# Choice of the half of a paired weight buffer that each work item reads

A Trainium2 kernel in Tile, reviewed for correctness before it was run.

## The reference

~~~python
import jax, jax.numpy as jnp
from jax import lax
import numpy as np
D_MODEL = 2048
BATCH = 1
SEQ = 256
DEPTH = 1
PLE_DIM = 256
D_CONV = D_MODEL // 2
CONV_K = 3
D_REC = D_MODEL // 2
HG_HEAD_DIM = 128
HG_HEADS = D_REC // HG_HEAD_DIM
HG_VDIM = D_REC // HG_HEADS
CHUNK = 64
EPS = 1e-6
LB_FLOOR = 1e-30
IN_SPLITS = [D_CONV, D_CONV, D_CONV, D_CONV,
             D_REC, D_REC, D_REC, D_REC,
             D_MODEL, D_MODEL]
IN_COLS = sum(IN_SPLITS)
kernel_name = "hybrid_shortconv_hgrn2_gated_merge"
def rmsnorm(x, g):
    xf = x.astype(jnp.float32)
    y = xf * lax.rsqrt(jnp.mean(xf * xf, axis=-1, keepdims=True) + EPS)
    return (y * g.astype(jnp.float32)).astype(x.dtype)
def causal_dwconv3(u, w):
    up = jnp.pad(u, ((0, 0), (CONV_K - 1, 0), (0, 0)))
    s = u.shape[1]
    return up[:, 0:s] * w[0] + up[:, 1:s + 1] * w[1] + up[:, 2:s + 2] * w[2]
def hgrn2_chunked(q, k, v, log_f):
    bn, sn, h, kd = q.shape
    vd = v.shape[-1]
    n = sn // CHUNK
    def to_chunks(t):
        return t.reshape(bn, n, CHUNK, h, t.shape[-1]).transpose(1, 0, 3, 2, 4)
    qc, kc, vc, fc = to_chunks(q), to_chunks(k), to_chunks(v), to_chunks(log_f)
    causal = jnp.tril(jnp.ones((CHUNK, CHUNK), dtype=bool))[:, :, None]
    causal_f = causal.astype(jnp.float32)
    def step(state, inp):
        qn, kn, vn, fn = inp
        b = jnp.cumsum(fn, axis=2)
        inter = jnp.einsum('bhtk,bhkv->bhtv', qn * jnp.exp(b), state)
        diff = b[:, :, :, None, :] - b[:, :, None, :, :]
        decay = jnp.exp(jnp.where(causal, diff, 0.0)) * causal_f
        a = jnp.einsum('bhtk,bhtsk,bhsk->bhts', qn, decay, kn)
        o = inter + jnp.einsum('bhts,bhsv->bhtv', a, vn)
        b_last = b[:, :, -1:, :]
        state = (jnp.exp(b_last[:, :, 0, :])[..., None] * state
                 + jnp.einsum('bhsk,bhsv->bhkv', kn * jnp.exp(b_last - b), vn))
        return state, o
    s0 = jnp.zeros((bn, h, kd, vd), jnp.float32)
    _, o = lax.scan(step, s0, (qc, kc, vc, fc))
    return o.transpose(1, 0, 3, 2, 4).reshape(bn, sn, h, vd)
def setup_inputs(seed: int = 0) -> dict:
    key = jax.random.key(seed)
    ks = jax.random.split(key, 16)
    f32 = jnp.float32
    nrm = lambda k, shp: jax.random.normal(k, shp, f32)
    return {
        "x": nrm(ks[0], (BATCH, SEQ, D_MODEL)),
        "p": nrm(ks[1], (DEPTH, BATCH, SEQ, PLE_DIM)),
        "norm_mix_g": 1.0 + 0.02 * nrm(ks[2], (DEPTH, D_MODEL)),
        "w_in": nrm(ks[3], (DEPTH, D_MODEL, IN_COLS)) * D_MODEL ** -0.5,
        "conv_w": nrm(ks[4], (DEPTH, CONV_K, D_CONV)) * CONV_K ** -0.5,
        "lb_param": 0.1 * nrm(ks[5], (DEPTH, D_REC)),
        "hg_norm_g": 1.0 + 0.02 * nrm(ks[6], (DEPTH, D_REC)),
        "w_a_out": nrm(ks[7], (DEPTH, D_CONV, D_MODEL)) * D_CONV ** -0.5,
        "w_b_out": nrm(ks[8], (DEPTH, D_REC, D_MODEL)) * D_REC ** -0.5,
        "w_o": nrm(ks[9], (DEPTH, D_MODEL, D_MODEL)) * D_MODEL ** -0.5,
        "ple_norm_g": 1.0 + 0.02 * nrm(ks[10], (DEPTH, D_MODEL)),
        "w_ple_gate": nrm(ks[11], (DEPTH, D_MODEL, D_MODEL)) * D_MODEL ** -0.5,
        "w_ple_proj": nrm(ks[12], (DEPTH, PLE_DIM, D_MODEL)) * PLE_DIM ** -0.5,
        "final_norm_g": 1.0 + 0.02 * nrm(ks[13], (D_MODEL,)),
    }
def reference(x, p, norm_mix_g, w_in, conv_w, lb_param, hg_norm_g, w_a_out, w_b_out,
              w_o, ple_norm_g, w_ple_gate, w_ple_proj, final_norm_g):
    dt = x.dtype
    bn, sn, _ = x.shape
    lb_sm = jax.nn.softmax(lb_param.astype(jnp.float32), axis=0)
    lb_all = jnp.cumsum(lb_sm, axis=0) - lb_sm[0]
    split_idx = [int(s) for s in np.cumsum(IN_SPLITS)[:-1]]
    for i in range(DEPTH):
        h = rmsnorm(x, norm_mix_g[i])
        u = h @ w_in[i]
        c_g, b_g, xa, za, q, fl, iv, og, ga, gb = jnp.split(u, split_idx, axis=-1)
        ya = b_g * causal_dwconv3(c_g * xa, conv_w[i]) * jax.nn.silu(za)
        lb = jnp.clip(lb_all[i], 0.0, 1.0 - 1e-6)
        flf = fl.astype(jnp.float32)
        log_f = jnp.logaddexp(jnp.log(jnp.maximum(lb, LB_FLOOR)),
                              jnp.log1p(-lb) + jax.nn.log_sigmoid(flf))
        kk = (1.0 - lb) * jax.nn.sigmoid(-flf)
        hshape = (bn, sn, HG_HEADS, HG_HEAD_DIM)
        o = hgrn2_chunked(jax.nn.silu(q.astype(jnp.float32)).reshape(hshape),
                          kk.reshape(hshape),
                          iv.astype(jnp.float32).reshape(bn, sn, HG_HEADS, HG_VDIM),
                          log_f.reshape(hshape))
        o = o * lax.rsqrt(jnp.mean(o * o, axis=-1, keepdims=True) + EPS)
        o = o.reshape(bn, sn, D_REC) * hg_norm_g[i].astype(jnp.float32)
        yb = o.astype(dt) * jax.nn.silu(og)
        m = jax.nn.sigmoid(ga) * (ya @ w_a_out[i]) + jax.nn.sigmoid(gb) * (yb @ w_b_out[i])
        x = x + m @ w_o[i]
        gate = jax.nn.sigmoid(rmsnorm(x, ple_norm_g[i]) @ w_ple_gate[i])
        x = x + gate * (p[i] @ w_ple_proj[i])
    return rmsnorm(x, final_norm_g)
_drawn_inputs = setup_inputs
def setup_inputs(seed=0):
    import zlib
    import numpy as np
    out = dict(_drawn_inputs(seed))
    spreads = {}
    factors = {'norm_mix_g': 4.066,
     'hg_norm_g': 64.0,
     'ple_norm_g': 64.0,
     'final_norm_g': 7.689,
     'p': 8.0,
     'w_ple_gate': 8.0,
     'w_ple_proj': 8.0}
    for name, (base, spread) in spreads.items():
        noise = np.random.default_rng([zlib.crc32(name.encode()), seed]).standard_normal(out[name].shape)
        drawn = base * np.exp(spread * noise) if base else spread * noise
        out[name] = __import__('jax').numpy.asarray(drawn.astype(out[name].dtype))
    for name, factor in factors.items():
        out[name] = (out[name] * factor).astype(out[name].dtype)
    return out
~~~

## The kernel before

This version gave wrong values:

~~~text
output 0 (1, 256, 2048): relative error 1.388e+00 (under 2e-2 is asked for); farthest at (0, 101, 1806): -34.032569885253906 for 24.492387771606445
~~~

Parts that the change does not touch are left out, as marked.

~~~python
from contextlib import ExitStack
import numpy as np
import concourse.bass as bass
import concourse.tile as tile
from concourse import mybir
from concourse._compat import with_exitstack
F32 = mybir.dt.float32
F32R = mybir.dt.float32r
AF = mybir.ActivationFunctionType
ALU = mybir.AluOpType
PSUM = bass.MemoryType.PSUM
P = 128
T = 256
NT = T // P
D = 2048
KT = D // P
DC = 1024
DR = 1024
NH = 8
CW = 512
PLE = 256
EPS = 1e-6
WARM = 8
LB_FLOOR = 1e-30
LB_MAX = 1.0 - 1e-6
SCAN = 64
LEVELS = [32, 16, 8, 4]
SEVEN = [(6,), (0, 2, 4, 6), (0, 2, 4, 6), (0, 2, 4, 6)]
NARROW, Q = len(LEVELS), 32
_FIELD = {"c": 0, "b": 2, "xa": 4, "za": 6, "q": 8, "f": 10, "iv": 12, "og": 14, "ga": 16, "gb": 20}
IN_ORDER = [(n, j) for j in range(2) for n in ("f", "q", "iv", "og", "c", "xa", "za", "b")]
IN_ORDER += [(n, j) for j in range(4) for n in ("ga", "gb")]
PRM_GMIX, PRM_GPLE, PRM_GHG, PRM_LB, PRM_CONV = 0, 16, 32, 40, 48
PRM_N = 72
PAD_CONST, PAD_SMALL = 8, 64
@with_exitstack
def hybrid_kernel(ctx, tc, xT, x, pT, prm, gfin, masks, w_in, w_a, w_b, w_o, w_pg, w_pp, out):
    nc = tc.nc
    const = ctx.enter_context(tc.tile_pool(name="const", bufs=1))
    wp = ctx.enter_context(tc.tile_pool(name="wp", bufs=1))
    small = ctx.enter_context(tc.tile_pool(name="small", bufs=1))
    ps = ctx.enter_context(tc.tile_pool(name="ps", bufs=1, space=PSUM))
    big = ctx.enter_context(tc.tile_pool(name="big", bufs=1))
    dram = ctx.enter_context(tc.tile_pool(name="dram", bufs=1, space=bass.MemoryType.DRAM))
    pools, closers = {}, {}
    def open_pool(name, side):
        closers[name] = ExitStack()
        pools[name] = closers[name].enter_context(
            tc.tile_pool(name=name, bufs=1, side=side, reuse_waits="tile")
        )
    def close_pool(name):
        closers.pop(name).close()
        del pools[name]
    open_pool("branch", "right")
    open_pool("tmp1", "right")
    state = {"tmp": "tmp1"}
    uid = [0]
    def nm(s):
        uid[0] += 1
        return f"{s}_{uid[0]}"
    def t4(tag="t4", bufs=None):
        bufs = bufs or {"tmp1": 8, "tmp2": 3, "tmp3": 5}[state["tmp"]]
        return pools[state["tmp"]].tile([P, 1024], F32, tag=tag, bufs=bufs, name=nm(tag))
    def bank(tag):
        return ps.tile([P, CW], F32, tag=tag, bufs=4, name=nm(tag))
    def sc(n, tag="sc", bufs=12):
        return small.tile([P, n], F32, tag=tag, bufs=bufs, name=nm(tag))
    loaded = {}
    parts = {}
    sums = {}
    groups = [("PP", j, w_pp, j, "pT") for j in range(4)]
    for n, (kind, j) in enumerate(IN_ORDER):
        groups.append((kind, j, w_in, n, "hT"))
        if kind == "gb":
            groups.append(("A", j, w_a, j, "yaT"))
            groups.append(("B", j, w_b, j, "ybT"))
    groups += [("O", j, w_o, j, "mT") for j in range(4)]
    groups += [("PG", j, w_pg, j, "x1T") for j in range(4)]
    items = []
    for gi, (kind, j, w, g, op) in enumerate(groups):
        if kind == "gb":
            continue
        for c in range(w.shape[2]):
            it = {"gi": gi, "kind": kind, "j": j, "c": c, "last": c == w.shape[2] - 1}
            if kind != "ga":
                key = ("PP", j // 2) if kind == "PP" else (gi, c // 2)
                items.append(dict(it, w=(w, g, c), raw=key, slot=len(items) % 2))
            elif c in SEVEN[j]:
                items.append(dict(it, kind="S", w=(w, g, c), raw=(gi, c)))
            else:
                for n in range(2):
                    items.append(
                        dict(it, kind="C", n=n, w=(w, g + n, c), raw=(gi, c), slot=n, last=it["last"] and n == 1)
                    )
    def raw_of(pos):
        it = items[pos]
        if it["raw"] not in loaded:
            if it["kind"] == "S":
                t = pools["st"].tile([P, 2, 2 * CW], F32, tag="sraw", bufs=2, name=nm("sraw"))
            else:
                t = wp.tile([P, 2, 2 * CW], F32, tag="raw", bufs=3, name=nm("raw"))
            loaded[it["raw"]] = t
        return loaded[it["raw"]]
    def load(pos):
        it = items[pos]
        if it["raw"] not in loaded:
            raw, (w, g, c) = raw_of(pos), it["w"]
            if it["kind"] in ("S", "C"):
                for n in range(2):
                    nc.sync.dma_start(out=raw[:, n, :], in_=w[g + n, :, c, :])
            elif pos < APART:
                for i in range(2):
                    w, g, c = items[pos + i]["w"]
                    nc.sync.dma_start(out=raw[:, i, :], in_=w[g, :, c, :])
            else:
                nc.sync.dma_start(out=raw, in_=w[g, :, c : c + 2, :])
    def pair_of(pool, n, tags=("whi", "wlo"), width=2 * CW):
        return tuple(pool.tile([P, width], F32R, tag=tag, bufs=n, name=nm(tag)) for tag in tags)
    def cut(hi, lo, src):
        a = nc.scalar.activation(out=hi, in_=src, func=AF.Copy)
        v = nc.vector.tensor_tensor(out=lo, in0=src, in1=hi.bitcast(F32), op=ALU.subtract)
        state["splits"] = (a.ins, v.ins)
    def split(pos, halves=(0, 1)):
        it = items[pos]
        load(pos)
        src = raw_of(pos)[:, it.get("slot", 0), :]
        if pos not in parts:
            spare = pos >= gate and (pos - gate) % 10 >= 4
            parts[pos] = pair_of(pools["late"], 6) if spare else pair_of(wp, 4)
        hi, lo = parts[pos]
        s = slice(halves[0] * CW, (halves[-1] + 1) * CW)
        cut(hi[:, s], lo[:, s], src[:, s])
    def combine_weights(pos):
        st = pools["st"]
        raw = raw_of(pos).rearrange("p n (k c) -> p (n k) c", k=2)
        b22 = pair_of(st, 1, ("bhi", "blo"), CW)
        cut(b22[0], b22[1], raw[:, 3, :])
        nc.vector.tensor_tensor(out=raw[:, 0::2], in0=raw[:, 2:4], in1=raw[:, 0::2], op=ALU.subtract)
        nc.vector.tensor_tensor(out=raw[:, 3], in0=raw[:, 3], in1=raw[:, 0], op=ALU.subtract)
        nc.vector.tensor_tensor(out=raw[:, 1], in0=raw[:, 1], in1=raw[:, 3], op=ALU.subtract)
        ts = []
        for i in range(2):
            hi, lo = pair_of(st, 3, ("thi", "tlo"))
            cut(*(v.rearrange("p (n c) -> p n c", n=2) for v in (hi, lo)), raw[:, i::2])
            ts += [(hi[:, n * CW : (n + 1) * CW], lo[:, n * CW : (n + 1) * CW]) for n in range(2)]
        sums[pos] = (b22, *ts)
    last_group = len(items) - w_pg.shape[2]
    gate = len(items) - 4 * w_pg.shape[2]
    parked = next(n for n, it in enumerate(items) if it["kind"] == "A" and it["j"] == 3)
    begun = next(n for n, it in enumerate(items) if it["kind"] == "C" and it["c"] == 3 and it["n"] == 1)
    LEAD, AHEAD = 3, 4
    FIRST = 4
    TOKENS, NORM = FIRST + 6, FIRST + 10
    APART = 16
    prm_t = const.tile([P, PRM_N], F32, name="prm_t")
    praw = pools["tmp1"].tile([P, 1024], F32, tag="X", bufs=4, name="praw")[:, : 2 * T]
    pop = pools["tmp1"].tile([P, 1024], F32R, tag="X", bufs=4, name="pop")
    pop = pop.rearrange("p (w k t) -> p w k t", w=2, k=2)
    state["pT"] = (pop[:, 0], pop[:, 1])
    xraw = [t4() for _ in range(4)]
    def load_x(k, n):
        nc.sync.dma_start(
            out=xraw[k // 4].rearrange("p (k t) -> p k t", k=4)[:, k % 4 : k % 4 + n, :], in_=xT[:, k : k + n, :]
        )
    def load_half(pos, i, eng):
        w, g, c = items[pos]["w"]
        s = slice(i * CW, (i + 1) * CW)
        eng.dma_start(out=raw_of(pos)[:, pos % 2, s], in_=w[g, :, c, s])
    load_half(0, 0, nc.scalar)
    for k in range(2):
        nc.sync.dma_start(out=praw[:, k * T : (k + 1) * T], in_=pT[:, k, :])
    load_half(0, 1, nc.scalar)
    for i in range(2):
        load_half(1, i, nc.sync)
    nc.sync.dma_start(out=prm_t, in_=prm)
    for c in (2, 3):
        for i in range(2):
            load_half(c, i, nc.sync)
    for c in (0, 1):
        for i in range(2):
            load_half(FIRST + c, i, nc.sync)
        load_x(2 * c, 2)
    load_x(4, 2)
    load_x(6, 2)
    if PAD_CONST:
        nc.gpsimd.memset(const.tile([P, PAD_CONST], F32, name="pad"), 0.0)
    if PAD_SMALL:
        nc.gpsimd.memset(small.tile([P, PAD_SMALL], F32, name="pad_small"), 0.0)
    mhalf = const.tile([P, 8], F32, name="mhalf")
    nc.gpsimd.memset(mhalf, -0.5)
    nc.scalar.activation(out=sc(8, "table", 1), in_=mhalf, func=AF.Exp)
    carry = const.tile([P, T], F32, name="carry")
    nc.gpsimd.memset(carry, 1.0)
    nc.gpsimd.memset(carry.rearrange("p (n c) -> p n c", c=SCAN)[:, :, 0:1], 0.0)
    near_m = const.tile([P, NARROW, Q], mybir.dt.int32, name="near_m")
    full_m = const.tile([P, 4, P], mybir.dt.int32, name="full_m")
    pw_d = dram.tile([P, 4, 2 * CW], F32, name="pw_d")
    def gain(base, k):
        return prm_t[:, base + k : base + k + 1]
    def operand(pool, tag, n):
        return tuple(pool.tile([P, n, T], F32R, tag=tag + x, bufs=1, name=nm(tag + x)) for x in "hl")
    def put(op, k, src, scale=None):
        hi, lo = op[0][:, k, :], op[1][:, k, :]
        if scale is None:
            nc.scalar.activation(out=hi, in_=src, func=AF.Copy)
            nc.vector.tensor_tensor(out=lo, in0=src, in1=hi.bitcast(F32), op=ALU.subtract)
        else:
            nc.scalar.activation(out=hi, in_=src, func=AF.Identity, scale=scale)
            nc.vector.scalar_tensor_tensor(
                out=lo, in0=src, scalar=scale, in1=hi.bitcast(F32), op0=ALU.mult, op1=ALU.subtract
            )
    def rsqrt_of(ss, n, width, tag):
        v = sc(n, tag + "v", 2)
        nc.vector.tensor_scalar(
            out=v, in0=ss, scalar1=1.0 / width, scalar2=EPS, op0=ALU.mult, op1=ALU.add
        )
        r = sc(n, tag + "r", 2)
        nc.gpsimd.tensor_tensor(out=r, in0=v, in1=mhalf[:, :n], op=ALU.pow)
        return r
    def blocks(ap):
        return ap.rearrange("p (c b e) -> p c b e", b=4, e=32)
    def spread(ap, t):
        return ap.rearrange("p (b c t e) -> p t c b e", b=4, c=4, t=NT)[:, t]
    def to_dram(src, tag, bufs):
        d = dram.tile([P, 4, T], F32, tag=tag, bufs=bufs, name=nm(tag))
        to = d.rearrange("(b i) a x -> a i b x", b=4)
        for a in range(4):
            nc.sync.dma_start(out=to[a], in_=src[32 * a : 32 * a + 32, :].rearrange("i (b x) -> i b x", b=4))
        return d
    def square_turn(dst, src):
        nc.vector.transpose(
            out=dst.rearrange("p (k a e) -> p a k e", a=4, e=32), in_=src.rearrange("p (a k e) -> p a k e", a=4, e=32)
        )
    def turned(src, lag, dst=None):
        d = to_dram(src, "turn", 3)
        yield
        nc.sync.dma_start(out=src, in_=d.rearrange("p a x -> p (a x)"))
        for _ in range(lag):
            yield
        dst = t4() if dst is None else dst
        square_turn(dst, src)
        return dst
    def scaled(psum, dst, turn=False):
        for t in range(NT):
            nc.scalar.activation(
                out=spread(dst, t) if turn else dst[:, t * CW : (t + 1) * CW],
                in_=blocks(psum[t]) if turn else psum[t], func=AF.Identity,
                scale=state["rstd1"][:, t : t + 1],
            )
    def sig(psum, dst):
        for t in range(NT):
            nc.scalar.activation(
                out=dst[:, t * CW : (t + 1) * CW], in_=psum[t], func=AF.Sigmoid,
                scale=state["rstd1"][:, t : t + 1],
            )
    def times(psum, other, dst):
        for t in range(NT):
            s = slice(t * CW, (t + 1) * CW)
            nc.vector.scalar_tensor_tensor(
                out=dst[:, s], in0=psum[t], scalar=state["rstd1_2"][:, t : t + 1], in1=other[:, s],
                op0=ALU.mult, op1=ALU.mult,
            )
    def plain_times(psum, other, dst):
        for t in range(NT):
            nc.vector.tensor_tensor(
                out=spread(dst, t), in0=blocks(psum[t]), in1=blocks(other[:, t * CW : (t + 1) * CW]), op=ALU.mult
            )
    def segments(ap):
        return ap.rearrange("p (h k s c) -> p h k s c", h=4, k=2, c=SCAN)
    def ep_f(j, psum):
        fl = t4()
        scaled(psum, fl, True)
        sn = yield from turned(fl, 4)
        sg = t4()
        nc.scalar.activation(out=sg, in_=sn, func=AF.Sigmoid)
        yield
        nc.scalar.activation(out=sn, in_=sn, func=AF.Sigmoid, scale=-1.0)
        kT = t4("kT", 1)
        one, low = (state[n][:, j * 4 : j * 4 + 4] for n in ("oml", "lbm"))
        for h in range(4):
            s = slice(h * T, (h + 1) * T)
            nc.vector.tensor_scalar(
                out=sg[:, s], in0=sg[:, s], scalar1=one[:, h : h + 1], scalar2=low[:, h : h + 1],
                op0=ALU.mult, op1=ALU.add,
            )
        yield
        for h in range(4):
# ... lines 288 to 336 left out
    def hgrn(j):
        kT, qT, b, tot, v, og = (state[n, j] for n in ("kT", "qT", "b", "tot", "v", "og"))
        tmp = pools["tmp1"]
        a = tmp.tile([P, 2, 4, P], F32, tag="a", bufs=1, name=nm("a"))
        nc.gpsimd.memset(a, 0.0)
        near = tmp.tile([P, 4, Q], F32, tag="near", bufs=1, name=nm("near"))
        aoff = tmp.tile([P, 4, P], F32, tag="aoff", bufs=1, name=nm("aoff"))
# ... lines 344 to 352 left out
        def decays(B):
# ... lines 354 to 356 left out
            if B > SCAN:
                nc.scalar.activation(out=el, in_=halves(y, B)[0], func=AF.Exp, scale=-1.0)
                nc.scalar.activation(out=er, in_=br, func=AF.Exp)
            else:
                n, h = 1024 // B, B // 2
                ref = bl[:, :, h - 1 : h].to_broadcast([P, n, B])
# ... lines 363 to 369 left out
        def combine(e, B):
            X = operands()
            ev = tiles(e, B)
            xv = X.rearrange("p w h (n two c) -> p w h n two c", two=2, c=B // 2)
            for w, src in ((0, tiles(kT, B)), (1, tiles(qT, B))):
                for half in range(2):
                    blk = half if w == 0 else 1 - half
                    nc.vector.tensor_tensor(
                        out=xv[:, w, :, :, half, :], in0=ev[:, :, blk, :, half, :], in1=src[:, :, blk, :, half, :],
# ... lines 379 to 401 left out
        for B in LEVELS:
            e = decays(B)
            yield
            Xs.append(combine(e, B))
            yield
        f, rf = (t4()[:, :512] for _ in range(2))
# ... lines 408 to 607 left out
    def token_sums():
        nu = len(SEVEN[1])
        state["S"] = pair_of(pools["st"], 1, ("shi", "slo"), nu * 4 * P)
        state["S"] = tuple(v.rearrange("p (u s t) -> p u s t", u=nu, s=4) for v in state["S"])
        for half in (1, 0):
            F, S = t4(), t4()
# ... lines 614 to 643 left out
    def ep_bb(j, psum):
# ... lines 645 to 652 left out
        if j == 3:
            m = yield from turned(m, 3)
            put_m(j, m)
        else:
            state["m", j] = to_dram(m, f"m{j}", 1)
            yield
    def unpark():
        srcs = []
        for j in range(3):
# ... lines 662 to 667 left out
            if j == 2:
                srcs.append(t4())
                nc.sync.dma_start(out=srcs[2], in_=state["m", 2].rearrange("p a x -> p (a x)"))
                yield
# ... lines 672 to 744 left out
    def last_norm(t):
# ... lines 746 to 751 left out
        for q in (2, 0, 3, 1):
# ... lines 753 to 756 left out
            elif q == 2:
                nc.vector.tensor_scalar(out=d, in0=d, scalar1=r, scalar2=None, op0=ALU.mult)
            else:
                nc.vector.scalar_tensor_tensor(
                    out=d, in0=d, scalar=r, in1=state["gfin"][:, s], op0=ALU.mult, op1=ALU.mult
                )
            (nc.scalar if q == 1 else nc.sync).dma_start(out=out[:, t, s], in_=d)
    def ep_last(t, halves):
        for h, psum in enumerate(halves):
# ... lines 766 to 768 left out
    epilogues = {
        "f": ep_f, "q": ep_q, "iv": ep_iv, "og": ep_og, "c": ep_c, "xa": ep_xa, "za": ep_za, "b": ep_b,
        "A": ep_a, "B": ep_bb, "O": ep_o, "PG": ep_pg, "PP": ep_pp,
    }
    state["hT"] = operand(big, "x", KT)
    warm = pools["tmp1"].tile([P, 4, P], F32, tag="aoff", bufs=1, name="warm")
# ... lines 775 to 782 left out
    def load_tokens(q):
        if q == 0:
            state["ss1"] = sc(2 * NT, "ss1", 1)
        xtok.append(t4())
        nc.sync.dma_start(out=xtok[q], in_=x[:, q // 2, (q % 2) * 1024 : (q % 2 + 1) * 1024])
    def add_squares(q):
# ... lines 789 to 826 left out
    def load_gfin():
        g = state["gfin"] = pools["tmp3"].tile([P, D], F32, name="gfin_t")
# ... lines 829 to 831 left out
    def third_part():
# ... lines 833 to 836 left out
        xs = pools["tmp3"].tile([P, NT, D], F32, name="xs")
# ... lines 838 to 865 left out
    def count_products(j):
        order = [it for it in items if it["kind"] in ("S", "C") and it["j"] == j]
        used.clear()
        left.clear()
# ... lines 870 to 880 left out
    def unit_products(pos):
        it = items[pos]
        c, h = it["c"], state["hT"]
        def x_of(r, t):
# ... lines 885 to 897 left out
    def pinned(start):
        traced = nc.cur_bb.bb.instructions
        for engine in (i.engine for i in state["splits"]):
            chain = [i for i in traced[max(start - 400, 0) :] if i.engine == engine]
            fresh = {i.name for i in traced[start:]}
            for a, b in zip(chain, chain[1:]):
                if b.name in fresh:
                    tc.add_manual_dep(
# ... lines 906 to 912 left out
    done = 0
    for pos, it in enumerate(items[:last_group]):
        mark = len(nc.cur_bb.bb.instructions)
        kind, j, c, last = (it[n] for n in ("kind", "j", "c", "last"))
        _, _, w, g, opname = groups[it["gi"]]
# ... lines 918 to 921 left out
        if pos == parked:
            close_pool("st")
            open_pool("m", "left")
            state["mT"] = operand(pools["m"], "m", KT)
            active.append(unpark())
        if pos + 2 < len(items) and items[pos + 2]["kind"] == "S":
            combine_weights(pos + 2)
        while done < min(pos + 1 + ahead(pos), len(items)):
            if done < 2:
                for i in range(2):
                    if done == 0:
                        put_p(i)
                    split(done, (i,))
            else:
                with ExitStack() as behind:
                    for i in state["copied"] if done >= FIRST else ():
                        behind.enter_context(tc.issue_after(i))
                    for k in range(2 * (done - FIRST), min(2 * (done - FIRST) + 2, KT)) if done >= FIRST else ():
                        put_x(k)
                    split(done)
# ... lines 942 to 957 left out
        if pos == NORM + 4:
            active.append(ep_f(0, waiting))
            step(active[-1])
            nc.gpsimd.memset(full_m, 0)
# ... lines 962 to 965 left out
        if kind in ("S", "C"):
# ... lines 967 to 973 left out
            if kind == "C" and c == nch - 1:
                ep_gates(j, it["n"], banks)
        else:
            if c == 0:
                psum = [bank("s" if kind == "PP" and j >= 2 else "g") for _ in range(NT)]
            hi, lo = parts.pop(pos)
            for i in range(2):
                k = 2 * c + i
                s = slice(i * CW, (i + 1) * CW)
                for t in range(NT):
                    product(psum[t], state[opname], k, t, hi[:, s], lo[:, s], k == 0, k == 2 * nch - 1)
        for q in range(done, min(done + AHEAD, len(items)) if pos >= FIRST else 0):
            if items[q]["kind"] == "S" and "st" not in pools:
                break
            load(q)
# ... lines 989 to 993 left out
        if pos == begun:
            finish()
            second_part()
            active.append(token_sums())
        if kind == "O" and j == 0 and c == nch - 3:
            finish()
# ... lines 1000 to 1004 left out
        if last and kind not in ("S", "C"):
# ... lines 1006 to 1011 left out
            if not (kind == "f" and j == 0):
                active.append(epilogues[kind](j, psum))
                step(active[-1])
        if begun < pos < parked + 8:
            pinned(mark)
    load_pw(3)
    nlast = len(items) - last_group
    for t, halves in ((0, (0, 1)), (1, (0,)), (1, (1,))):
        bk, n = bank("g"), CW // 2
        for c in range(nlast):
            if done < len(items):
                split(done)
                done += 1
            hi, lo = parts[last_group + c]
            for i in range(2):
                k = 2 * c + i
                s = slice(i * CW + halves[0] * n, i * CW + (halves[-1] + 1) * n)
                product(bk[:, : len(halves) * n], state["x1T"], k, t, hi[:, s], lo[:, s], k == 0, k == KT - 1)
            if c % 2:
                advance()
        if t == 0:
            active.append(ep_last(t, [bk[:, h * n : (h + 1) * n] for h in halves]))
        else:
            last_half(t, halves[0], bk[:, :n])
    last_norm(1)
# ... lines 1037 to 1053 left out
def kernel(**inputs):
    import concourse.bacc as bacc
    from concourse.bass_utils import run_bass_kernel_spmd
    a = {k: np.asarray(v) for k, v in inputs.items()}
    x2, p2 = _in_order(a["x"].reshape(T, D)), _in_order(a["p"].reshape(T, PLE))
    w_in = a["w_in"].reshape(D, -1)
# ... lines 1060 to 1085 left out
    args = [
        nc.dram_tensor(f"in_{n}", v.shape, mybir.dt.from_np(v.dtype), kind="ExternalInput").ap()
        for n, v in arrays.items()
    ]
    out = nc.dram_tensor("out_0", (P, NT, D), F32, kind="ExternalOutput").ap()
    with tile.TileContext(nc) as tc:
        hybrid_kernel(tc, *args, out)
    r = run_bass_kernel_spmd(nc, [{f"in_{n}": v for n, v in arrays.items()}], core_ids=[0])
    got = r.results[0]["out_0"]
    return _in_order(got.transpose(1, 0, 2).reshape(T, D)).reshape(1, T, D)
~~~

## The change

The kernel streams its weights as a flat list of items. Most items load two neighbouring row blocks of one group into the two halves of a `raw` tile. The change takes an item's half from its own place in the group, `c % 2`, or `j % 2` for the `PP` groups that share a tile, in place of its position in the whole list. The choice then holds however many items the mixed `ga`/`gb` groups contribute.

~~~diff
--- before.py
+++ after.py
@@ -83,9 +83,9 @@
         for c in range(w.shape[2]):
             it = {"gi": gi, "kind": kind, "j": j, "c": c, "last": c == w.shape[2] - 1}
             if kind != "ga":
                 key = ("PP", j // 2) if kind == "PP" else (gi, c // 2)
-                items.append(dict(it, w=(w, g, c), raw=key, slot=len(items) % 2))
+                items.append(dict(it, w=(w, g, c), raw=key, slot=(j if kind == "PP" else c) % 2))
             elif c in SEVEN[j]:
                 items.append(dict(it, kind="S", w=(w, g, c), raw=(gi, c)))
             else:
                 for n in range(2):
~~~

## The check

The check is the build for the chip, then a run in the instruction-level simulator with its race detector on. The run must end, and the outputs must be finite and agree with the reference within bounds. The ways it can end:

A. it passes
B. a data race: two accesses to the same memory (SBUF, PSUM or DRAM) that nothing orders, a PSUM bank conflict among them
C. a semaphore race: a wait that different increments can meet, or an increment or clear that is not ordered with a wait and can change what the wait sees
D. deadlock or hang: instructions wait on each other for ever, whether the build finds the cycle, the simulator stops, or the run times out
E. NaN or inf turns up in an output or on the way
F. wrong values: finite, but they differ from the reference by more than the check allows
G. a read of memory that was never written or still holds another tile's data, or an access out of bounds
H. the build refuses the kernel: no space, an operand or instruction that the hardware rules do not allow, or a check of the builder such as low-precision accumulation
I. the chip stops the program with an error

## The review, before the run

**What the slot must match.** `split` reads `raw_of(pos)[:, it.get("slot", 0), :]`. The ordinary load is `nc.sync.dma_start(out=raw, in_=w[g, :, c : c + 2, :])`, issued for the first item of a pair. Keys are `(gi, c // 2)` and items are loaded in list order, so that first item has even `c`. Block `c` therefore lies in half `c % 2`, which is the new expression.

**Why the old one was wrong.** Four `PP` items and 16 groups of 8 give 132 items before the first `ga`.
- `SEVEN[0] = (6,)` gives one S item and 7×2 C items, 15 in all, so `A` with j=0 starts at 147, an odd position.
- The later `ga` groups give 4 + 8 = 12 items, and `A` and `B` give 4 each, so the parity never recovers.
- Every `A`, `B`, `O` and `PG` item read its partner's weights. The mixer output and the gate become almost uncorrelated with the reference, which fits the reported 1.388.

**Early loads.**
- `load_half` still uses `pos % 2`, but only for positions 0 to 5. For 0–3, `j % 2 == pos % 2`; for 4 and 5, `c` is 0 and 1.
- The `pos < APART` branch writes `raw[:, i, :]` from `items[pos + i]`. Positions 6 to 15 lie in `f` (4–11) and `q` (12–19), both starting even, so half `i` holds `c % 2 == i`.

**PP.** Each `PP` group has one block (256 rows, two k-tiles). Using `c` would send both sharers to half 0; the `j` case avoids that.

**S and C items.** C items keep `slot=n`, matching `raw[:, n, :]` from `w[g + n, :, c, :]`. S items have no slot and default to half 0, the `ga` weights, apparently the plain B11/B21 factors. With `LEAD = 3`, that split should be traced before `combine_weights(pos + 2)` overwrites the tile. The definition of `ahead` is not shown, but the change does not alter it.

**Key collisions.** `(gi, c)` for S/C and `(gi, c // 2)` for the rest never share a `gi`.

**Ordering and slots.** The reader of each paired `raw` tile depends on the same DMA as before, since one transfer fills both halves. For separately filled early tiles the slot values are unchanged. The tiles, tags, buffer counts, instruction count and trace order are the same. The old version built and ran to a finite comparison, so a new race, cycle or space failure has no visible source.

**Buffers at the end.** The last eight `PG` items are 24–31 past `gate`. Modulo 10 they take six `late` pairs and two `wp` pairs, within 6 and 4. `gate` counts from the end, so the odd list length does not disturb this.

**Seven-product units.** `combine_weights` forms B12−B11, B22−B12, B22−B12+B11 and B21 minus the last. These are the Winograd factors, one with its sign turned. Its first in-place subtraction reads `raw[:, 2]` as the first output's minuend before replacing it, so ascending element order is safe.

`token_sums` runs `for half in (1, 0)`, so the `c = 6` unit is prepared first. It starts after `begun`, five items ahead of the S item in group j=0. Reading it too early would have given a refused read in the old run.

**Least trust.** `count_products` and `unit_products` are mostly left out. Group j=0 starts with C items and reaches its only S item late, so start and stop flags must be generic in the order. A sign error there would give finite wrong values that the old permutation could have hidden. The shared code and the 4 + 4 mix in the other groups make that unlikely.

**Numerics.** Weights and operands are split into high and low float32r parts; seven-product cancellation is small against 2e-2.

Chances: A 0.86, B 0.01, C 0.005, D 0.01, E 0.01, F 0.09, G 0.005, H 0.005, I 0.005.

Forecast: A

## The result

The version passed the check.

## Why

The new expression restores agreement between the half of a `raw` tile that a load fills and the half that `split` reads.

**Paired loads.** The ordinary load is `nc.sync.dma_start(out=raw, in_=w[g, :, c : c + 2, :])`. It runs once per key `(gi, c // 2)`, at the pair's first item, where `c` is even. Block `c` therefore lies in half `c % 2`. `split` reads `raw_of(pos)[:, it.get("slot", 0), :]`, and the slot is now `c % 2`.

**What the list position did.** In a group other than `PP`, the old `len(items) % 2` agrees with `c % 2` only if that group starts at an even position.
- The first groups give 4 `PP` items and 16 × 8 = 128 more, so the first `ga` group starts at 132.
- `SEVEN[0]` is `(6,)`, which gives one S item and 7 × 2 C items, 15 in all.
- `A` with j=0 therefore starts at 147.
- Later groups add 4 + 8 = 12 items for `ga`, 4 each for `A` and `B` (1024 rows in blocks of 256), and 8 for each `O` and `PG` group. All are even, so every one of these paired groups starts odd.

Each `A`, `B`, `O` and `PG` item then took its partner's block while `product` still used k-tile `k = 2 * c + i`. The values were finite and wrong. The earlier run reported a relative error of 1.388, and with this one expression changed the kernel passes. The two runs together settle the cause.

**`PP` items.** Each `PP` group has one block, so `c` is always 0, and two groups share the key `("PP", j // 2)`. Hence `j if kind == "PP" else c`. With plain `c % 2`, `PP` groups 1 and 3 would read the columns of groups 0 and 2: wrong values again (not run).

**Early loads still written by position.** `load_half` writes `raw_of(pos)[:, pos % 2, s]` for positions 0 to 5. At 0–3 the position equals `j`, and at 4 and 5 `c` is 0 and 1. The `pos < APART` branch covers the pairs from 6 to 15, inside groups that start at 4 and 12, so half `i` holds `c % 2 == i`. If an odd number of items stood before the `f` group, `load_half` would disagree with the new slot (not run); the `APART` branch counts `i` from the pair's first item and does not use the parity of the position.

**S and C items.** Their loads put `w[g + n, :, c, :]` in `raw[:, n, :]`. C items keep `slot=n`, and S items default to half 0, the `ga` factors. The change does not touch them.

**Ordering and space.** Tags, buffer counts, DMAs and trace order are as before; only the source slice of `split` differs. Tile derives the dependences from the accesses, so each cut still waits for the transfers that fill its half.

**Not settled.** The runs do not show how much of the old error each of `A`, `B`, `O` and `PG` carried. They show no margin below the bound. The pass also covers `count_products` and `unit_products`, whose code is mostly left out, but only by result.

## On a chip

The simulator pass does not show that a chip gives the same rounding in the float32r high and low parts or in the activation functions; the Trainium skill's page "ScalarE: Activation LUTs" reports `exp` off by up to 165 ULP on trn2 for inputs in [1,2). Nothing shown is a run on a chip, so the margin there is open.

## The review in hindsight

The forecast of A was right. The deciding step was the count: 132 items before the first `ga`, 15 in it, "so `A` with j=0 starts at 147, an odd position". It explained the earlier wrong values and the reach of the repair at once. The review then checked the code that still indexes by position, `load_half` and the `APART` branch, which is where a fill that disagreed with the new slot would have shown.

One small gap: "`A` and `B` give 4 each" is stated without its derivation. It follows from 1024 rows in blocks of 256, and the parity argument holds for any even number. The remaining chance on F went to left-out code in the seven-product path. The review rightly named that as the place of least trust, and the pass answers it.

## What to carry to other kernels

When a buffer half is chosen by parity, take it from the same index that the load uses, not from a position in a flat list. One group of odd length shifts the parity of the later groups until another odd one restores it, and the result can be finite but wrong, as here. After such a change, check every other place that still computes the half from the position, and check kinds whose own index never advances, as `PP` here with one block per group.
